# Two-layer block: gated LRU and Fourier mixing, then latent attention

A Trainium2 kernel in Tile, and a series of changes to it. Each change is traced through the code, then its result is given.

The kernel runs two residual layers over 256 context and 1024 latent positions. Layer 0 projects the modulated input through `in0`, runs a convolution and a two-way gated recurrence over eight channel blocks and a Fourier mixing over four, and ends in an output projection and `layer_norm`. Layer 1 forms normalised latents in `in1`, a gate, and attention with a maximum pass before the exponential. Most large matmuls use high and low F32R parts made by `split` and summed by three matmuls in PSUM. Side work, such as the conditioning units in `ada_work`, is emitted between the matmuls of larger loops by `spread`; semaphores derived from tile reads and writes, and from slot reuse, order the engines.

## The inputs

The reference program's inputs, by name, type and shape:

~~~text
x: float32 [1, 1024, 1024]
c: float32 [1, 1024]
ctx: float32 [1, 256, 1024]
c_ctx: float32 [1024]
ada_w: float32 [2, 1024, 3072]
ada_b: float32 [2, 3072]
ln_g: float32 [2, 1024]
ln_b: float32 [2, 1024]
w_in_rf: float32 [1, 1024, 3072]
conv_w: float32 [1, 4, 1024]
conv_b: float32 [1, 1024]
lru_gate_w: float32 [1, 2, 2, 16, 64, 64]
lru_gate_b: float32 [1, 2, 2, 1024]
lru_lambda: float32 [1, 2, 1024]
fnet_w: float32 [1, 4, 128, 128]
fnet_b: float32 [1, 512]
w_out_rf: float32 [1, 1536, 1024]
w_in_mla: float32 [1, 1024, 1440]
q_norm_g: float32 [1, 256]
kv_norm_g: float32 [1, 128]
w_uq: float32 [1, 256, 1536]
w_ukv: float32 [1, 128, 2048]
w_out_mla: float32 [1, 1024, 1024]
~~~

## The kernel

This version passes the check below. Parts that the changes do not touch are left out, as marked.

~~~python
from contextlib import ExitStack
import numpy as np
import concourse.bass as bass
import concourse.tile as tile
from concourse import mybir
F32 = mybir.dt.float32
F32R = mybir.dt.float32r
AF = mybir.ActivationFunctionType
ALU = mybir.AluOpType
AX = mybir.AxisListType
PSUM = bass.MemoryType.PSUM
DRAM = bass.MemoryType.DRAM
P = 128
D = 1024
NC = 256
NL = 1024
T = NC + NL
KT = D // P
NT = T // P
H = 16
ALPHA = 4.0 ** 0.25
SCALE = 96.0 ** -0.5
LN_EPS = 1e-6
RMS_EPS = 1e-6
PB = 4
WA = 6
CH3 = ((0, 512), (512, 512), (1024, 256))
def _body(ctx, tc, ap, out, dbg=None):
    nc = tc.nc
    V, S, G, TE = nc.vector, nc.scalar, nc.gpsimd, nc.tensor
    dbg = dbg or {}
    def load(o, i):
        nc.sync.dma_start(out=o, in_=i)
    def f(x):
        return x.bitcast(F32)
    def pool(name, bufs=1, space=None, side=None):
        st = ExitStack()
        kw = {} if space is None else {"space": space}
        if side:
            kw["side"] = side
        p = st.enter_context(tc.tile_pool(name=name, bufs=bufs, reuse_waits="tile", **kw))
        return p, st.close
    def copy(eng, o, i):
        if eng is S:
            S.copy(out=o, in_=i)
        else:
            eng.tensor_copy(out=o, in_=i)
    def split(hi, lo, src, eh, el):
        copy(eh, hi, src)
        el.tensor_tensor(out=lo, in0=src, in1=f(hi), op=ALU.subtract)
    def mm3(o, lh, ll, rh, rl, start, stop):
        TE.matmul(o, lh, rh, start=start, stop=False)
        TE.matmul(o, lh, rl, start=False, stop=False)
        TE.matmul(o, ll, rh, start=False, stop=stop)
    const, const_c = pool("const")
    dram = ctx.enter_context(tc.tile_pool(name="dram", bufs=1, space=DRAM))
    ident = const.tile([P, P], F32, name="ident")
    load(ident, ap["ident"])
    vec = const.tile([P, ap["vec"].shape[1]], F32, name="vec")
# ... lines 60 to 65 left out
    def vv(n, i=0, w=1):
        return vec[:, off[n] + i : off[n] + i + w]
    lam = vv("lam", 0, 16)
    vpos = const.tile([P, 16], F32, name="vpos")
    vneg = const.tile([P, 16], F32, name="vneg")
    sp_p, sp_c = pool("sp")
    t0 = sp_p.tile([P, 16], F32, name="sp0")
    t1 = sp_p.tile([P, 16], F32, name="sp1")
    t2 = sp_p.tile([P, 16], F32, name="sp2")
    V.tensor_scalar(out=t0, in0=lam, scalar1=-1.0, scalar2=None, op0=ALU.mult)
    V.tensor_tensor(out=t1, in0=lam, in1=t0, op=ALU.min)
    S.activation(out=t1, in_=t1, func=AF.Exp)
    V.tensor_scalar(out=t2, in0=t1, scalar1=2.0, scalar2=None, op0=ALU.add)
    V.reciprocal(out=t2, in_=t2)
    V.tensor_tensor(out=t1, in0=t1, in1=t2, op=ALU.mult)
    V.tensor_tensor(out=t2, in0=t1, in1=t1, op=ALU.mult)
    NS = 8
    V.tensor_scalar(out=vneg, in0=t2, scalar1=2.0 / (2 * NS + 1), scalar2=2.0 / (2 * NS - 1), op0=ALU.mult, op1=ALU.add)
    for k in range(NS - 2, -1, -1):
        V.tensor_tensor(out=vneg, in0=vneg, in1=t2, op=ALU.mult)
        V.tensor_scalar(out=vneg, in0=vneg, scalar1=2.0 / (2 * k + 1), scalar2=None, op0=ALU.add)
    V.tensor_tensor(out=vneg, in0=vneg, in1=t1, op=ALU.mult)
    V.tensor_scalar(out=t0, in0=t0, scalar1=0.0, scalar2=None, op0=ALU.max)
    V.tensor_tensor(out=vpos, in0=vneg, in1=t0, op=ALU.add)
    V.tensor_scalar(out=vneg, in0=vpos, scalar1=-8.0, scalar2=None, op0=ALU.mult)
    V.tensor_scalar(out=vpos, in0=vpos, scalar1=8.0, scalar2=None, op0=ALU.mult)
    sp_c()
    cw = const.tile([P, 512], F32, name="cw")
    sw = const.tile([P, 512], F32, name="sw")
    z_ps, z_psc = pool("z_ps", 2, space=PSUM)
    g_ps, g_psc = pool("g_ps", 2, space=PSUM)
    def gtile(nm):
        return g_ps.tile([P, 512], F32, tag="g", name=nm)
    cond = const.tile([P, KT, 32], F32, name="cond")
    V.memset(cond, 0.0)
    cnd = const.tile([P, KT, 2], F32, name="cnd")
    load(cnd, ap["cond"])
    sgc = const.tile([P, KT, 2], F32, name="sgc")
    S.activation(out=sgc, in_=cnd, func=AF.Sigmoid)
    V.tensor_tensor(out=cond[:, :, 0:2], in0=cnd, in1=sgc, op=ALU.mult)
    mod = const.tile([P, 2, 2, 16], F32, name="mod")
    gate_dr = dram.tile([2, 2, D], F32, name="gate_dr")
    ut_p, ut_c = pool("ut", side="left")
    uh = [ut_p.tile([P, T], F32R, name=f"uh{k}") for k in range(KT)]
    ul = [ut_p.tile([P, T], F32R, name=f"ul{k}") for k in range(KT)]
    w_p, w_c = pool("w0", 2, side="left")
    ada_p, ada_c = pool("ada", side="right")
    def ada_mm(acc, w, kt, start, stop):
        for j in range(4):
            TE.matmul(acc[32 * j : 32 * j + 32, :], cond[:, kt, :], w[:, 512 * j : 512 * j + 512],
                      start=start, stop=stop, tile_position=(0, 32 * j))
    def ada_units(src, row, nm):
        us = []
        for kt in range(KT):
            def u(kt=kt):
                w = aw_p.tile([P, 2048], F32, tag="adaw", name=f"adaw{nm}{kt}")
# ... lines 122 to 130 left out
    def ada_mod(l, row):
# ... lines 132 to 135 left out
        for m in range(2):
            V.tensor_tensor(out=mod[:, l, m, :].rearrange("p (j b) -> p j b", b=4),
                            in0=tr.rearrange("p b (j r) -> p j b r", r=32)[:, :, :, m],
                            in1=bias, op=ALU.add)
        V.tensor_scalar(out=mod[:, l, :, 8:16], in0=mod[:, l, :, 8:16], scalar1=1.0, scalar2=None, op0=ALU.add)
    def ada_gate(row):
        gb = ada_p.tile([P, 512], F32, name="adagb")
        load(gb, ap["adab_g"])
        V.tensor_tensor(out=row, in0=row, in1=gb, op=ALU.add)
        for l in range(2):
            for hf in range(2):
                j = 2 * l + hf
                load(gate_dr[l][:, 512 * hf : 512 * hf + 512], row[32 * j : 32 * j + 2, :])
    a0_p, a0_c = pool("adaw0", 8, side="right")
    fw = a0_p.tile([P, 512], F32, bufs=1, name="fw")
    dft = [a0_p.tile([P, P], F32, bufs=1, name=n) for n in ("cosd", "sind")]
    def ada_part(h):
        acc = gtile(f"ada0{h}")
        for kt in range(KT):
            w = a0_p.tile([P, 512], F32, tag="adaw", name=f"adaw0{h}{kt}")
# ... lines 156 to 159 left out
        row = a0_p.tile([P, P], F32, tag="row", bufs=2, name=f"adarow0{h}")
        V.tensor_copy(out=row, in_=acc[:, 0:P])
        tr = gtile(f"adatr0{h}")
        TE.transpose(tr[:, 0:P], row, ident)
        bias = vv("adab0", 0, 16).rearrange("p (s h i) -> p s h i", s=2, i=2)
        for m in range(2):
            V.tensor_tensor(out=mod[:, 0, m, :].rearrange("p (s h i) -> p s h i", s=2, i=2)[:, :, h, :],
                            in0=tr[:, 0:P].rearrange("p (s i r) -> p s i r", s=2, r=32)[:, :, :, m],
                            in1=bias[:, :, h, :], op=ALU.add)
        V.tensor_scalar(out=mod[:, 0, :, 8 + 2 * h : 10 + 2 * h], in0=mod[:, 0, :, 8 + 2 * h : 10 + 2 * h],
                        scalar1=1.0, scalar2=None, op0=ALU.add)
    xt_p, xt_c = pool("xt", 3, side="right")
    def u0(kt):
        x = xt_p.tile([P, T], F32, tag="xt", name=f"xt{kt}")
        load(x, ap["x_cm"][:, kt, :])
        for m, (a, b) in ((1, (0, NC)), (0, (NC, T))):
            V.tensor_scalar(out=x[:, a:b], in0=x[:, a:b], scalar1=mod[:, 0, m, 8 + kt : 9 + kt],
                            scalar2=mod[:, 0, m, kt : kt + 1], op0=ALU.mult, op1=ALU.add)
        split(uh[kt], ul[kt], x, S, V)
    def fold_dft():
        load(fw, ap["fw"])
        for d, n, o in zip(dft, ("cosd", "sind"), (cw, sw)):
            load(d, ap[n])
            ps = gtile(f"ps_{n}")
            TE.matmul(ps, d, fw, start=True, stop=True)
            S.copy(out=o, in_=ps)
    row1 = ada_p.tile([P, 512], F32, name="adarow1")
    rowg = ada_p.tile([P, 512], F32, name="adarowg")
    ada_work = ada_units(ap["ada_1"], row1, "m") + [lambda: ada_mod(1, row1)]
    ada_work += ada_units(ap["ada_g"], rowg, "g") + [lambda: ada_gate(rowg)]
    y_dr = dram.tile([12, P, T], F32, name="y_dr")
    def spread(work, n, i):
        return work[len(work) * i // n : len(work) * (i + 1) // n]
    def in0(m, work=()):
        wh, wl = ws.pop(m) if m in ws else w0_load(m)
        z = z_ps.tile([P, 1536], F32, tag="z", name=f"z{m}")
        for kt in range(KT):
            for wi, ui in ((wh, uh), (wh, ul), (wl, uh)):
                for a, n in CH3:
                    TE.matmul(z[:, a : a + n], wi[:, kt, :], ui[kt][:, a : a + n],
                              start=(kt == 0 and ui is uh and wi is wh),
                              stop=(kt == KT - 1 and wi is wl))
            for u in spread(work, KT, kt):
                u()
        return z
    def w0_load(m):
        w = w_p.tile([P, KT, P], F32, tag="w", name=f"w0_{m}")
        load(w, ap["w0"][m])
        wh = w_p.tile([P, KT, P], F32R, tag="wh", name=f"w0h_{m}")
        wl = w_p.tile([P, KT, P], F32R, tag="wl", name=f"w0l_{m}")
        split(wh, wl, w, V, G)
        return wh, wl
    ws = {}
    for h in range(4):
# ... lines 214 to 220 left out
    xt_c()
    a0_c()
    aw_p, aw_c = pool("adaw", 1, side="right")
    def silu_gate(m, p, work=()):
        z = in0(12 + m, work)
        sg = p.tile([P, T], F32, tag="sg", name=f"sg{m}")
        S.activation(out=sg, in_=z[:, :T], func=AF.Sigmoid)
        V.tensor_tensor(out=sg, in0=sg, in1=z[:, :T], op=ALU.mult)
        return sg
    def put(m, y):
        load(y_dr[m], y)
    lru, lru_c = pool("lru", side="right")
    def conv(j, work=()):
        z = in0(j, work)
        xc = lru.tile([P, T], F32, tag="xc", bufs=2, name=f"xc{j}")
        S.activation(out=xc, in_=z[:, :T], func=AF.Identity, scale=vv("convw", 4 * j + 1), bias=vv("convb", j))
        for k in (0, 2, 3):
            for s, e in ((0, NC), (NC, T)):
                lo, hi = max(s, s + 1 - k), min(e, e + 1 - k)
                V.scalar_tensor_tensor(out=xc[:, lo:hi], in0=z[:, lo + k - 1 : hi + k - 1],
                                       scalar=vv("convw", 4 * j + k), in1=xc[:, lo:hi], op0=ALU.mult, op1=ALU.add)
        gw = lru.tile([P, 4, P], F32, tag="gw", name=f"gw{j}")
        load(gw, ap["gw"][j])
        gh = lru.tile([P, 4, P], F32R, tag="gh", name=f"gh{j}")
        gl = lru.tile([P, 4, P], F32R, tag="gl", name=f"gl{j}")
        split(gh, gl, gw, V, G)
        xh = lru.tile([P, T], F32R, tag="xh", name=f"xh{j}")
        xl = lru.tile([P, T], F32R, tag="xl", name=f"xl{j}")
        split(xh, xl, xc, V, V)
        return xc, gh, gl, xh, xl
    def lt(nm):
        return lru.tile([P, T], F32, tag="lt", bufs=9, name=nm)
    def gate_units(j, c):
        xc, gh, gl, xh, xl = c
        gt = {}
        us = []
        for d in range(2):
            for g in range(2):
                for a, n in CH3:
                    def u(d=d, g=g, a=a, n=n):
                        if a == 0:
                            gt[d, g] = lt(f"gate{d}{g}_{j}")
                        ps = gtile(f"gps{j}{d}{g}{a}")
                        i = 2 * d + g
                        mm3(ps[:, :n], gh[:, i, :], gl[:, i, :], xh[:, a : a + n], xl[:, a : a + n], True, True)
                        S.activation(out=gt[d, g][:, a : a + n], in_=ps[:, :n], func=AF.Sigmoid, bias=vv("gateb", 4 * j + i))
                    us.append(u)
        return us, gt
    def lru_chain(j, xc, gt):
        hs = []
        th, aa = [], []
        for d in range(2):
            th.append(lt(f"th{d}_{j}"))
            S.activation(out=th[d], in_=gt[d, 0], func=AF.Tanh, scale=vpos[:, 8 * d + j : 8 * d + j + 1])
        for d in range(2):
            aa.append(lt(f"aa{d}_{j}"))
            S.activation(out=aa[d], in_=gt[d, 0], func=AF.Exp, scale=vneg[:, 8 * d + j : 8 * d + j + 1])
        for d in range(2):
            G.tensor_tensor(out=gt[d, 1], in0=gt[d, 1], in1=xc, op=ALU.mult)
        for d in range(2):
            S.activation(out=gt[d, 0], in_=aa[d], func=AF.Square)
            V.scalar_tensor_tensor(out=th[d], in0=gt[d, 0], scalar=1.0, in1=th[d], op0=ALU.add, op1=ALU.mult)
        for d in range(2):
            S.activation(out=th[d], in_=th[d], func=AF.Sqrt)
        for d in range(2):
            r, i, a, t = gt[d, 0], gt[d, 1], aa[d], th[d]
            V.tensor_tensor(out=i, in0=i, in1=t, op=ALU.mult)
            if d == 0:
                V.tensor_tensor_scan(out=r[:, 0:NC], data0=a[:, 0:NC], data1=i[:, 0:NC],
                                     initial=0.0, op0=ALU.mult, op1=ALU.add)
                V.tensor_tensor_scan(out=r[:, NC:T], data0=a[:, NC:T], data1=i[:, NC:T],
                                     initial=r[:, NC - 1 : NC], op0=ALU.mult, op1=ALU.add)
            else:
                c = slice(NC - 1, None, -1)
                l = slice(T - 1, NC - 1, -1)
                V.tensor_tensor_scan(out=r[:, c], data0=a[:, c], data1=i[:, c],
                                     initial=0.0, op0=ALU.mult, op1=ALU.add)
                V.tensor_tensor_scan(out=r[:, l], data0=a[:, l], data1=i[:, l],
                                     initial=r[:, 0:1], op0=ALU.mult, op1=ALU.add)
            hs.append(r)
        G.tensor_tensor(out=hs[0], in0=hs[0], in1=hs[1], op=ALU.add)
        if "hs" in dbg:
            load(dbg["hs"][j], hs[0])
        return hs[0]
    cv = conv(0)
    for j in range(8):
        us, gt = gate_units(j, cv)
        aw1 = spread(ada_work, 8, j)
        nxt = None
        if j + 1 < 8:
            nxt = conv(j + 1, us[:8] + aw1[:1] + us[8:])
            us = []
        if j + 1 < 8:
            h = lru_chain(j, cv[0], gt)
            sg = silu_gate(j, lru, aw1[1:])
        else:
            sg = silu_gate(j, lru, us + aw1)
            h = lru_chain(j, cv[0], gt)
        V.tensor_tensor(out=sg, in0=sg, in1=h, op=ALU.mult)
        put(j, sg)
        cv = nxt
    lru_c()
    aw_c()
# ... lines 324 to 326 left out
    fus = [ft_p.tile([P, T], F32, name=f"fu{i}") for i in range(2)]
    evs = ft_p.tile([P, 640], F32, name="ev")
    ods = ft_p.tile([P, 640], F32, name="od")
    fold = ft_p.tile([P, 4, 256], F32, name="fold")
    tabs = {}
    for n in ("cos_h", "cos_l", "sin_h", "sin_l"):
        t = ft_p.tile([P, 2, 2, 256], F32R, name=n)
        G.dma_start(out=t, in_=ap[n])
        tabs[n] = t
    tc_c = ft_p.tile([P, P], F32, name="cos_c")
    load(tc_c, ap["cos_c"])
    tc_s = ft_p.tile([P, P], F32, name="sin_c")
    load(tc_s, ap["sin_c"])
    alt = ft_p.tile([P, 256 + P], F32, name="alt")
    load(alt, ap["alt"])
    NLH, NCH = NL // 2, NC // 2
    def fourier(g, work=()):
# ... lines 344 to 360 left out
        mid = ft_p.tile([P, 4], F32, tag="mid", name=f"mid{g}")
        V.tensor_copy(out=mid[:, 0:1], in_=u[:, NCH : NCH + 1])
        V.tensor_copy(out=mid[:, 2:3], in_=ev[:, NCH + 256 : NCH + 257])
        for q, (s, n) in enumerate(((0, NC), (NC, NL))):
            pr = ft_p.tile([P, 2], F32, tag=f"pr{q}", name=f"pr{g}{q}")
# ... lines 366 to 368 left out
        fo = fo_p.tile([P, T], F32, tag=f"fo{g}", name=f"fo{g}")
        al = ft_p.tile([P, 256 + P], F32, tag="al", name=f"al{g}")
        oo = ft_p.tile([P, 256], F32, tag="oo", name=f"oo{g}")
        mo = ft_p.tile([P, 5], F32, tag="mo", name=f"mo{g}")
        cc = ft_p.tile([P, 2 * P], F32, tag="cc", name=f"cc{g}")
        hl = {}
        def channel(n, f0, wt):
            def run():
                aps = gtile(f"aps{g}{n}")
                for i in range(4):
                    TE.matmul(aps[:, P * i : P * i + P], fold[:, f0 + i // 2, P * (i % 2) : P * (i % 2) + P], wt, start=True, stop=True)
                hi = ft_p.tile([P, 512], F32R, tag=f"{n}h", name=f"{n}h{g}")
                lo = ft_p.tile([P, 512], F32R, tag=f"{n}l", name=f"{n}l{g}")
                split(hi, lo, aps, S, V)
                hl[n] = (hi, lo)
            return run
# ... lines 385 to 396 left out
        def ctx_out():
            pc = gtile(f"pc{g}")
            TE.matmul(pc[:, 0:P], cc[:, 0:P], tc_c, start=True, stop=True)
            TE.matmul(pc[:, P : 2 * P], cc[:, P : 2 * P], tc_s, start=True, stop=True)
            V.tensor_tensor(out=al[:, 256:], in0=al[:, 256:], in1=pc[:, 0:P], op=ALU.add)
            V.tensor_tensor(out=fo[:, 0:NCH], in0=al[:, 256:], in1=pc[:, P : 2 * P], op=ALU.subtract)
            V.tensor_tensor(out=fo[:, NC - 1 : NCH : -1], in0=al[:, 257:], in1=pc[:, P + 1 : 2 * P], op=ALU.add)
        def seq(n, tn, nm):
            o = gtile(f"{nm}{g}")
            hi, lo = hl[n]
            for e in range(2):
                for i in range(2):
                    c = slice(256 * e + P * i, 256 * e + P * i + P)
                    mm3(o[:, 256 * e : 256 * e + 256], hi[:, c], lo[:, c],
                        tabs[tn + "_h"][:, e, i, :], tabs[tn + "_l"][:, e, i, :], i == 0, i == 1)
            return o
        pes = {}
        def even():
            pes[0] = seq("a", "cos", "pe")
            V.tensor_tensor(out=al[:, 0:256], in0=al[:, 0:256], in1=pes[0][:, 0:256], op=ALU.add)
# ... lines 417 to 435 left out
    for g in range(4):
        sg = silu_gate(8 + g, fo_p, work)
        if g == 0:
            ft_c()
            wo_p, wo_c = pool("wo", 2, side="right")
            woh = [wo_p.tile([P, D], F32R, bufs=1, name=f"woh{k}") for k in range(WA)]
            wol = [wo_p.tile([P, D], F32R, bufs=1, name=f"wol{k}") for k in range(WA)]
# ... lines 443 to 445 left out
        def wo_load(k):
            r = w_p.tile([P, D], F32, tag="w", name=f"woraw{k}")
            load(r, ap["wo0"][:, k, :])
            split(woh[k], wol[k], r, S, V)
# ... lines 450 to 453 left out
    def y_load(t, p):
        yr = p.tile([P, 8, P], F32, tag="w" if p is w_p else "yr", name=f"yra{t}")
        load(yr, y_dr[0:8].rearrange("k p t -> p k t")[:, :, P * t : P * t + P])
        yh = wo_p.tile([P, 8, P], F32R, tag="yh", name=f"yha{t}")
        yl = wo_p.tile([P, 8, P], F32R, tag="yl", name=f"yla{t}")
        split(yh, yl, yr, S, G)
        ya[t] = (yh, yl)
# ... lines 461 to 468 left out
    nn = [n_p.tile([P, D], F32, name=f"n{t}") for t in range(NT)]
    raw_p, raw_c = pool("raw", 2, side="left")
    for k in range(WA, 12):
        r = raw_p.tile([P, D], F32, tag="raw", name=f"woraw{k}")
        load(r, ap["wo0"][:, k, :])
        woh.append(raw_p.tile([P, D], F32R, bufs=1, name=f"woh{k}"))
        wol.append(raw_p.tile([P, D], F32R, bufs=1, name=f"wol{k}"))
        split(woh[k], wol[k], r, S, V)
    gbc = [raw_p.tile([P, D], F32, bufs=1, name=f"gbc{m}") for m in range(2)]
    epsl = const.tile([P, 1], F32, name="epsl")
    V.memset(epsl, LN_EPS)
    y_ps, y_psc = pool("y_ps", 2, space=PSUM)
    n_dr = dram.tile([8, P, D], F32, name="n_dr")
    def layer_norm(h, o, p, nm):
        st = p.tile([P, 2, 6], F32, tag="st", name=f"st{nm}")
        for i in range(2):
            V.bn_stats(out=st[:, i, :], in_=h[:, 512 * i : 512 * i + 512])
        mv = p.tile([P, 2], F32, tag="mv", name=f"mv{nm}")
        V.bn_aggr(out=mv, in_=st.rearrange("p a b -> p (a b)"))
        rs = p.tile([P, 1], F32, tag="rs", name=f"rs{nm}")
# ... lines 489 to 491 left out
    for t in range(NT):
        m = 1 if t < 2 else 0
        if t not in ya:
            y_load(t, raw_p)
        yr = raw_p.tile([P, 4, P], F32, tag="yrb", bufs=1, name=f"yrb{t}")
        load(yr, y_dr[8:12].rearrange("k p t -> p k t")[:, :, P * t : P * t + P])
        yh = raw_p.tile([P, 4, P], F32R, tag="yh", name=f"yhb{t}")
        yl = raw_p.tile([P, 4, P], F32R, tag="yl", name=f"ylb{t}")
        split(yh, yl, yr, S, G)
        yhs, yls = ya.pop(t)
        yh = [yhs[:, k, :] for k in range(8)] + [yh[:, k, :] for k in range(4)]
# ... lines 503 to 506 left out
        x = raw_p.tile([P, D], F32, tag="xr", name=f"xr{t}")
        load(x, ap["x_tm"][t])
        ps = y_ps.tile([P, D], F32, tag="y", name=f"y{t}")
        for k in range(12):
            for a, b in ((yh, woh), (yh, wol), (yl, woh)):
                for hf in range(2):
                    TE.matmul(ps[:, 512 * hf : 512 * hf + 512], a[k], b[k][:, 512 * hf : 512 * hf + 512],
                              start=(k == 0 and a is yh and b is woh), stop=(k == 11 and a is yl))
        h = raw_p.tile([P, D], F32, tag="h", bufs=1, name=f"h{t}")
        V.tensor_tensor(out=h, in0=gbc[m], in1=ps, op=ALU.mult)
# ... lines 517 to 523 left out
    f1 = const.tile([P, 2, 2, 8], F32, name="f1")
# ... lines 525 to 528 left out
    sg_dr = dram.tile([8, P, NL], F32, name="sg_dr")
    o_dr = dram.tile([8, P, NL], F32, name="o_dr")
    lat_p, lat_c = pool("lat", side="right")
    qnh = [lat_p.tile([P, NL], F32R, name=f"qnh{k}") for k in range(2)]
    qnl = [lat_p.tile([P, NL], F32R, name=f"qnl{k}") for k in range(2)]
    kvh = lat_p.tile([P, T], F32R, name="kvh")
    kvl = lat_p.tile([P, T], F32R, name="kvl")
    u1_p, u1_c = pool("u1", side="right")
    kr_t = u1_p.tile([96, T], F32, name="kr_t")
    u1h = [u1_p.tile([P, NL], F32R, name=f"u1h{k}") for k in range(KT)]
    u1l = [u1_p.tile([P, NL], F32R, name=f"u1l{k}") for k in range(KT)]
    ub_p, ub_c = pool("ub", 4, side="right")
    def ub(nm):
        return ub_p.tile([P, 1024], F32R, tag="ub", name=nm)
    uchs = [ub(f"uch{i}").rearrange("p (k t) -> p k t", k=4) for i in range(2)]
    ucls = [ub(f"ucl{i}").rearrange("p (k t) -> p k t", k=4) for i in range(2)]
    uch = [uchs[k // 4][:, k % 4, :] for k in range(KT)]
    ucl = [ucls[k // 4][:, k % 4, :] for k in range(KT)]
    wgs = {}
    def wg_load(m, el):
        w = ub_p.tile([P, KT, P], F32, tag="wg", bufs=1, name=f"wg{m}")
        load(w, ap["w1g"][m])
        wh = ub(f"wgh{m}").rearrange("p (k c) -> p k c", k=KT)
        wl = ub(f"wgl{m}").rearrange("p (k c) -> p k c", k=KT)
        split(wh, wl, w, V, el)
        wgs[m] = (wh, wl)
    e_p, e_c = pool("e", 2, side="right")
    w1h = e_p.tile([P, KT, 416], F32R, bufs=1, name="w1h")
    w1l = e_p.tile([P, KT, 416], F32R, bufs=1, name="w1l")
    for k in range(KT):
        w1 = e_p.tile([P, 416], F32, tag="w1", bufs=4, name=f"w1_{k}")
        load(w1, ap["w1s"][:, k, :])
        split(w1h[:, k, :], w1l[:, k, :], w1, S if k % 2 else V, V if k % 2 else G)
    rope_c = e_p.tile([P, 8, 32], F32, bufs=1, name="rope_c")
    rope_s = e_p.tile([P, 8, 32], F32, bufs=1, name="rope_s")
    load(rope_c, ap["ropec_tm"])
    load(rope_s, ap["ropes_tm"])
    e_ps, e_psc = pool("e_ps", 2, space=PSUM)
    epsr = const.tile([P, 1], F32, name="epsr")
    V.memset(epsr, RMS_EPS)
    def u1_group(t0, nt):
        m = 1 if t0 < 2 else 0
        for k in range(KT):
            ps = e_ps.tile([P, 512], F32, tag="tr", bufs=3, name=f"tr{t0}{k}")
            n = P * nt
            for i in range(nt):
                TE.transpose(ps[:, P * i : P * i + P], nn[t0 + i][:, P * k : P * k + P], ident)
            tmp = e_p.tile([P, 512], F32, tag="u1f", bufs=3, name=f"u1f{t0}{k}")
            S.activation(out=tmp[:, :n], in_=ps[:, :n], func=AF.Identity,
                         scale=f1[:, m, 0, k : k + 1], bias=f1[:, m, 1, k : k + 1])
            if m:
                split(uch[k], ucl[k], tmp[:, :n], V, G)
            else:
                c = slice(P * (t0 - 2), P * (t0 - 2) + n)
                split(u1h[k][:, c], u1l[k][:, c], tmp[:, :n], V, G if k % 2 else V)
    qks = {}
    def in1(t):
        ps = e_ps.tile([P, 512], F32, tag="in1", name=f"in1_{t}")
        c0 = 0 if t >= 2 else 256 - 32
        for k in range(KT):
            if t < 2:
                a, b, tk = uch[k], ucl[k], slice(P * t, P * t + P)
            else:
                a, b, tk = u1h[k], u1l[k], slice(P * (t - 2), P * (t - 2) + P)
            mm3(ps[:, c0:416], a[:, tk], b[:, tk], w1h[:, k, c0:], w1l[:, k, c0:], k == 0, k == KT - 1)
        qk = e_p.tile([P, 416], F32, tag="qk", name=f"qk{t}")
        st = e_p.tile([P, 2, 6], F32, tag="st", name=f"rst{t}")
        mv = e_p.tile([P, 2, 2], F32, tag="mv", name=f"rmv{t}")
        rs = e_p.tile([P, 2], F32, tag="rs", name=f"rrs{t}")
        parts = ((0, 0, 256), (1, 256, 384)) if t >= 2 else ((1, 256, 384),)
        for i, a, b in parts:
            V.bn_stats(out=st[:, i, :], in_=ps[:, a:b])
            V.bn_aggr(out=mv[:, i, :], in_=st[:, i, :])
            V.scalar_tensor_tensor(out=rs[:, i : i + 1], in0=mv[:, i, 0:1], scalar=mv[:, i, 0:1], in1=mv[:, i, 1:2],
                                   op0=ALU.mult, op1=ALU.add)
        i0 = parts[0][0]
        S.activation(out=rs[:, i0:2], in_=rs[:, i0:2], func=AF.Sqrt, bias=epsr)
        V.reciprocal(out=rs[:, i0:2], in_=rs[:, i0:2])
        for i, a, b in parts:
            V.tensor_scalar(out=qk[:, a:b], in0=ps[:, a:b], scalar1=rs[:, i : i + 1], scalar2=None, op0=ALU.mult)
        if t < 2:
            V.tensor_copy(out=qk[:, 384:416], in_=ps[:, 384:416])
        else:
            kr = e_p.tile([P, 32], F32, tag="kr", name=f"kr{t}")
            V.tensor_copy(out=kr, in_=ps[:, 384:416])
            t1 = e_p.tile([P, 32], F32, tag="krt", name=f"krt{t}")
            k4 = kr.rearrange("p (a h r) -> p a h r", a=2, h=2)
            t4 = t1.rearrange("p (a h r) -> p a h r", a=2, h=2)
            s4 = rope_s[:, t - 2, :].rearrange("p (a h r) -> p a h r", a=2, h=2)
            for hf in range(2):
                G.tensor_tensor(out=t4[:, :, hf, :], in0=k4[:, :, 1 - hf, :], in1=s4[:, :, hf, :], op=ALU.mult)
            G.tensor_tensor(out=kr, in0=kr, in1=rope_c[:, t - 2, :], op=ALU.mult)
            G.tensor_tensor(out=qk[:, 384:416], in0=kr, in1=t1, op=ALU.add)
        qks[t] = qk
    def trq(t):
        qk = qks.pop(t)
        pt = e_ps.tile([P, 512], F32, tag="trq", name=f"trq{t}")
        tk = slice(P * t, P * t + P)
        if t >= 2:
            tl = slice(P * (t - 2), P * (t - 2) + P)
            for i in range(2):
                TE.transpose(pt[:, P * i : P * i + P], qk[:, P * i : P * i + P], ident)
        TE.transpose(pt[:, 256:384], qk[:, 256:384], ident)
        TE.transpose(pt[0:96, 384:512], qk[:, 320:416], ident)
        if t >= 2:
            for i in range(2):
                split(qnh[i][:, tl], qnl[i][:, tl], pt[:, P * i : P * i + P], S, V)
        split(kvh[:, tk], kvl[:, tk], pt[:, 256:384], S, V)
        S.copy(out=kr_t[64:96, tk], in_=pt[64:96, 384:512])
    u1_group(0, 2)
    u1_group(2, 4)
    for t in range(NT):
        if t == 4:
            u1_group(6, 4)
        if t == 6:
            wg_load(0, G)
        in1(t)
        if t:
            trq(t - 1)
    trq(NT - 1)
    e_c()
    n_c()
    e_psc()
    s_ps, s_psc = pool("s_ps", 4, space=PSUM)
    m_ps, m_psc = pool("m_ps", 2, space=PSUM)
    Qh, Ql, Kh, Kl = {}, {}, {}, {}
    def slots(p, i0):
        for i in (i0, i0 + 1):
            Qh[i] = p.tile([97, NL], F32R, name=f"Qh{i}")
            Ql[i] = p.tile([96, NL], F32R, name=f"Ql{i}")
            Kh[i] = p.tile([97, T], F32R, name=f"Kh{i}")
            Kl[i] = p.tile([96, T], F32R, name=f"Kl{i}")
            if i == 0:
                for t in range(NT):
                    G.tensor_copy(out=Kh[0][96:97, P * t : P * t + P], in_=one)
                S.copy(out=Kh[0][64:96, :], in_=kr_t[64:96, :])
                V.tensor_tensor(out=Kl[0][64:96, :], in0=kr_t[64:96, :], in1=f(Kh[0])[64:96, :], op=ALU.subtract)
            else:
                e = G if i == 1 else V
                e.tensor_copy(out=Kh[i][64:97, :], in_=f(Kh[0])[64:97, :])
                e.tensor_copy(out=Kl[i][64:96, :], in_=f(Kl[0])[64:96, :])
    pr_p, pr_c = pool("prep", side="left")
    one = pr_p.tile([1, P], F32, name="one")
    V.memset(one, 1.0)
    vt = {0: pr_p.tile([P, NT, 256], F32, name="v_even")}
# ... lines 674 to 676 left out
    def prep_quad(q):
        w = pr_p.tile([P, 2, 3, P], F32, tag="wq", name=f"wq{q}")
        load(w, ap["wq"][q])
        wh = pr_p.tile([P, 2, 3, P], F32R, tag="wqh", name=f"wqh{q}")
        wl = pr_p.tile([P, 2, 3, P], F32R, tag="wql", name=f"wql{q}")
        u = pr_p.tile([P, 512], F32, tag="wk", name=f"wk{q}")
        load(u, ap["wkv"][q])
        kh = pr_p.tile([P, 512], F32R, tag="wkh", name=f"wkh{q}")
        kl = pr_p.tile([P, 512], F32R, tag="wkl", name=f"wkl{q}")
        roth = pr_p.tile([P, NL], F32R, tag="roth", name=f"roth{q}")
        rotl = pr_p.tile([P, NL], F32R, tag="rotl", name=f"rotl{q}")
        quad[q] = [wh, wl, kh, kl, roth, rotl, None]
        def weights():
            for k in range(2):
                V.tensor_scalar(out=w[:, k, :, :], in0=w[:, k, :, :], scalar1=vv("qng", k), scalar2=None, op0=ALU.mult)
            split(wh, wl, w, V, G)
            V.tensor_scalar(out=u, in0=u, scalar1=vv("kvng"), scalar2=None, op0=ALU.mult)
            split(kh, kl, u, V, G)
        st = {}
        def ra(hf):
            def run():
                c = slice(512 * hf, 512 * hf + 512)
                pa = m_ps.tile([P, 512], F32, tag="m", name=f"pra{q}{hf}")
                for k in range(2):
                    mm3(pa, wh[:, k, 2, :], wl[:, k, 2, :], qnh[k][:, c], qnl[k][:, c], k == 0, k == 1)
                rc = pr_p.tile([P, 512], F32, tag="rc", name=f"rc{q}{hf}")
                load(rc, ap["ropec_cm"][:, c])
                rs = pr_p.tile([P, 512], F32, tag="rs", name=f"rs{q}{hf}")
                load(rs, ap["ropes_cm"][:, c])
                st[hf] = pr_p.tile([P, 512], F32, tag="rot", name=f"rot{q}{hf}")
# ... lines 707 to 709 left out
                V.tensor_tensor(out=st[hf], in0=st[hf], in1=rc, op=ALU.add)
                split(roth[:, c], rotl[:, c], st[hf], V, V)
            return run
        return [(weights, 1.0), (ra(0), 4.0), (ra(1), 4.0)]
    def prep_v(q):
        kh, kl = quad[q][2:4]
        def run(t):
            def r():
                quad[q][6] = vt[q % 2]
                pv = m_ps.tile([P, 512], F32, tag="m", name=f"pv{q}{t}")
                for i in range(2):
                    c = slice(P * (t + i), P * (t + i) + P)
                    mm3(pv[:, 256 * i : 256 * i + 256], kvh[:, c], kvl[:, c], kh[:, 256:512], kl[:, 256:512], True, True)
                S.copy(out=quad[q][6][:, t : t + 2, :].rearrange("p a b -> p (a b)"), in_=pv)
            return r
        return [(run(t), 0.8) for t in range(0, NT, 2)]
    def prep_pair(p):
        q, i = divmod(p, 2)
        wh, wl, kh, kl, roth, rotl, v = quad[q]
        sl = [2 * (p % 2), 2 * (p % 2) + 1]
        def qn(hf):
            def run():
                c = slice(512 * hf, 512 * hf + 512)
                pq = m_ps.tile([P, 512], F32, tag="m", name=f"pq{p}{hf}")
                for k in range(2):
                    mm3(pq, wh[:, k, i, :], wl[:, k, i, :], qnh[k][:, c], qnl[k][:, c], k == 0, k == 1)
                for a in range(2):
                    split(Qh[sl[a]][0:64, c], Ql[sl[a]][0:64, c], pq[64 * a : 64 * a + 64, :], S, V)
            return run
        def qr():
            for a in range(2):
                g = slice(64 * i + 32 * a, 64 * i + 32 * a + 32)
                V.tensor_copy(out=Qh[sl[a]][64:96, :], in_=f(roth)[g, :])
                V.tensor_copy(out=Ql[sl[a]][64:96, :], in_=f(rotl)[g, :])
        def kn(a0, n):
            def run():
                pk = m_ps.tile([P, 512], F32, tag="m", name=f"pk{p}{a0}")
                mm3(pk[:, :n], kh[:, P * i : P * i + P], kl[:, P * i : P * i + P], kvh[:, a0 : a0 + n], kvl[:, a0 : a0 + n], True, True)
                for a in range(2):
                    split(Kh[sl[a]][0:64, a0 : a0 + n], Kl[sl[a]][0:64, a0 : a0 + n], pk[64 * a : 64 * a + 64, :n], S, V)
            return run
        return [(kn(a0, n), 1.3) for a0, n in CH3] + [(qn(0), 1.5), (qr, 2.2), (qn(1), 1.5)]
    def max_pass(p):
        nm = pr_p.tile([P, 2, 8], F32, tag="nm", bufs=2, name=f"nm{p}")
        def unit(a, t):
            def run():
                s = 2 * (p % 2) + a
                m3 = pr_p.tile([P, 3], F32, tag="m3", bufs=3, name=f"m3{p}{a}{t}")
                for i, (a0, n) in enumerate(CH3):
                    ps = m_ps.tile([P, 512], F32, tag="m", name=f"mx{p}{a}{t}{i}")
                    TE.matmul(ps[:, :n], Qh[s][0:96, P * t : P * t + P], Kh[s][0:96, a0 : a0 + n], start=True, stop=True)
                    V.tensor_reduce(out=m3[:, i : i + 1], in_=ps[:, :n], axis=AX.X, op=ALU.max)
                V.tensor_reduce(out=nm[:, a, t : t + 1], in_=m3, axis=AX.X, op=ALU.max)
            return run
        def rows():
            pt = m_ps.tile([P, 512], F32, tag="m", name=f"mt{p}")
            TE.transpose(pt[0:16, 0:P], nm.rearrange("p a t -> p (a t)"), ident)
            row = pr_p.tile([16, P], F32R, tag="mrow", name=f"mrow{p}")
            V.tensor_scalar(out=row, in0=pt[0:16, 0:P], scalar1=-1.0, scalar2=None, op0=ALU.mult)
            for a in range(2):
                s = 2 * (p % 2) + a
                G.dma_start(out=Qh[s][96:97, :], in_=row[8 * a : 8 * a + 8, :])
        return [(unit(a, t), 2.0) for t in range(8) for a in range(2)] + [(rows, 0.5)]
    wait = [(lambda: None, 0.0)] * 4
    work = prep_quad(0)
    work = work[:1] + wait + work[1:] + prep_pair(0) + max_pass(0) + prep_v(0)
    step = 0
    for m in range(8):
        if m + 1 < 8:
            wg_load(m + 1, G)
        wh, wl = wgs.pop(m)
        for q in range(2):
            ps = s_ps.tile([P, 512], F32, tag="s", name=f"in1g{m}{q}")
            c = slice(512 * q, 512 * q + 512)
            for k in range(KT):
                mm3(ps, wh[:, k, :], wl[:, k, :], u1h[k][:, c], u1l[k][:, c], k == 0, k == KT - 1)
                for u, _ in spread(work, 128, step):
                    u()
                step += 1
            sg = eg_p.tile([P, 512], F32, tag="sg1", name=f"sg1_{m}{q}")
            S.activation(out=sg, in_=ps, func=AF.Sigmoid)
            V.tensor_tensor(out=sg, in0=sg, in1=ps, op=ALU.mult)
            load(sg_dr[m][:, c], sg)
    eg_c()
    ub_c()
    u1_c()
    at, at_c = pool("at", side="right")
    o_ps, o_psc = pool("o_ps", 1, space=PSUM)
    slots(at, 2)
    ones = at.tile([P, 64], F32, name="ones")
    V.memset(ones, 1.0)
    def attend(p, hf, kt, st):
# ... lines 802 to 804 left out
        if kt == 0:
            st["sg"] = at.tile([P, 512], F32, tag="sgt", bufs=2, name=f"sgt{p}{hf}")
            load(st["sg"], sg_dr[p][:, c])
            st["o"] = o_ps.tile([P, 512], F32, tag="o", name=f"po{p}{hf}")
            st["ra"] = [at.tile([P, 512], F32, tag=f"ra{a}", bufs=2, name=f"ra{p}{hf}{a}") for a in range(2)]
            st["e"] = []
        es = []
        for a in range(2):
            s = 2 * (p % 2) + a
            ps = s_ps.tile([P, 512], F32, tag="s", name=f"s{p}{hf}{kt}{a}")
# ... lines 815 to 817 left out
            e = at.tile([P, 512], F32, tag=f"p{a}", bufs=PB, name=f"p{p}{hf}{kt}{a}")
            S.activation(out=e, in_=ps, func=AF.Exp, scale=SCALE)
            es.append(e)
            if kt:
                ra = st["ra"][a]
                G.tensor_tensor(out=ra, in0=st["e"][0][a] if kt == 1 else ra, in1=e, op=ALU.add)
        st["e"].append(es)
        def pv(k):
            for a in range(2):
                TE.matmul(st["o"][64 * a : 64 * a + 64, :], quad[q][6][:, k, 128 * i + 64 * a : 128 * i + 64 * a + 64],
                          st["e"][k][a], start=(k == 0), stop=(k == NT - 1), tile_position=(0, 64 * a))
        if kt:
            pv(kt - 1)
        if kt == NT - 1:
            pv(kt)
            st["osb"] = at.tile([P, 512], F32, tag="osb", bufs=2, name=f"osb{p}{hf}")
            S.copy(out=st["osb"], in_=st["o"])
    def finish(p, hf, st):
        c = slice(512 * hf, 512 * hf + 512)
        def rows():
            st["rp"] = o_ps.tile([P, 512], F32, tag="r", name=f"rp{p}{hf}")
            for a in range(2):
                TE.matmul(st["rp"][64 * a : 64 * a + 64, :], ones, st["ra"][a], start=True, stop=True, tile_position=(0, 64 * a))
            st["ri"] = at.tile([P, 512], F32, tag="ri", name=f"ri{p}{hf}")
            V.tensor_tensor(out=st["sg"], in0=st["sg"], in1=st["osb"], op=ALU.mult)
        def piece(b):
            def run():
                d = slice(P * b, P * b + P)
                V.reciprocal(out=st["ri"][:, d], in_=st["rp"][:, d])
            return run
        def last():
            V.tensor_tensor(out=st["sg"], in0=st["ri"], in1=st["sg"], op=ALU.mult)
            load(o_dr[p][:, c], st["sg"])
        return [rows] + [piece(b) for b in range(4)] + [last]
    vt[1] = at.tile([P, NT, 256], F32, name="v_odd")
    tail = []
    for p in range(8):
# ... lines 855 to 867 left out
        else:
            pr_c()
            f1_p, f1_c = pool("fin1", 2, side="left")
            w1o = [f1_p.tile([P, D], F32R, bufs=1, name=f"w1oh{k}") for k in range(8)]
            w1p = [f1_p.tile([P, D], F32R, bufs=1, name=f"w1ol{k}") for k in range(8)]
            g1 = at.tile([P, D], F32, name="g1bc")
            def wo1_load(k):
                def run():
                    if k == 0:
                        load(g1, gate_dr[1][0:1, :].to_broadcast([P, D]))
                    r = f1_p.tile([P, D], F32, tag="raw", name=f"w1oraw{k}")
                    load(r, ap["wo1"][:, k, :])
                    V.tensor_tensor(out=r, in0=r, in1=g1, op=ALU.mult)
                    split(w1o[k], w1p[k], r, V, V)
                return run
            for k in range(8):
# ... lines 884 to 899 left out
    o_psc()
    m_psc()
    s_psc()
    fp, fc = pool("fin", 2, side="right")
    ln1 = fp.tile([P, 2, D], F32, bufs=1, name="ln1")
    ln0 = fp.tile([P, 2, D], F32, bufs=1, name="ln0")
    f_ps, f_psc = pool("f_ps", 3, space=PSUM)
    for t in range(8):
        orw = f1_p.tile([P, 8, P], F32, tag="raw", name=f"orw{t}")
        load(orw, o_dr.rearrange("k p t -> p k t")[:, :, P * t : P * t + P])
        op = f1_p if t == 0 else fp
        oh = op.tile([P, 8, P], F32R, tag="oh", bufs=1 if t == 0 else 2, name=f"oh{t}")
        ol = op.tile([P, 8, P], F32R, tag="ol", bufs=1 if t == 0 else 2, name=f"ol{t}")
        split(oh, ol, orw, S, V)
        x = fp.tile([P, D], F32, tag="hres", name=f"hres{t}")
        load(x, n_dr[t])
# ... lines 916 to 921 left out
        ps = f_ps.tile([P, D], F32, tag="y", name=f"yf{t}")
        h = fp.tile([P, D], F32, tag="h", name=f"hf{t}")
        st = fp.tile([P, 2, 6], F32, tag="st", name=f"stb{t}")
# ... lines 925 to 934 left out
        mv = fp.tile([P, 2], F32, tag="mv", name=f"mvb{t}")
        V.bn_aggr(out=mv, in_=st.rearrange("p a b -> p (a b)"))
        rs = fp.tile([P, 1], F32, tag="rs", name=f"rsb{t}")
# ... lines 938 to 949 left out
VEC = (("lam", 16), ("adab0", 16), ("adab1", 16), ("convw", 32), ("convb", 8), ("gateb", 32), ("fnetb", 4),
       ("lng", 8), ("lnb", 8), ("qng", 2), ("kvng", 1))
def _round12(x):
    b = np.ascontiguousarray(x, np.float32).view(np.uint32).astype(np.uint64)
    b = (b + 0x7FF + ((b >> 12) & 1)) & 0xFFFFF000
    return b.astype(np.uint32).view(np.float32)
def _constants():
# ... lines 957 to 960 left out
    def seq(n):
        i = np.arange(n // 2)
        ph = 2 * np.pi * ((i[:, None] * i[None, :]) % n) / n
        s = (n * P) ** -0.5
        return np.cos(ph) * s, np.sin(ph) * s
# ... lines 966 to 973 left out
    c["alt"] = np.tile(alt.astype(np.float32), (P, 1))
# ... lines 975 to 982 left out
    c["ropec_cm"] = np.ascontiguousarray(np.tile(rc.T, (4, 1)))
    c["ropes_cm"] = np.ascontiguousarray(np.tile(rs.T, (4, 1)))
# ... lines 985 to 988 left out
    def cm(v):
        return np.asarray(v).reshape(-1, P).T
# ... lines 991 to 1034 left out
def kernel(**inputs):
# ... lines 1036 to 1040 left out
    for n, v in arrays.items():
        feed[f"in_{n}"] = v
        aps[n] = nc.dram_tensor(f"in_{n}", v.shape, mybir.dt.from_np(v.dtype), kind="ExternalInput").ap()
    out = nc.dram_tensor("out_0", (1, NL, D), F32, kind="ExternalOutput").ap()
# ... lines 1045 to 1049 left out
~~~

## The check

Each version is built for the chip and then run in the instruction-level simulator with its race detector on. The run must end, and the outputs must be finite and agree with the reference within bounds. A version can fail by a data race (a PSUM bank conflict among them), a semaphore race, a deadlock, NaN or inf, wrong values, a read of memory that it has not written, or a refusal by the build. The simulator fills memory that was never written with NaN and refuses most reads of bytes that still belong to an earlier tile. Tile gives a tile its slot at its first write; tiles of one tag take their slots in the order in which the code first writes them, while other ready work may be reordered; a deadlock over slots is found when the kernel is built.

## Change 1, to the kernel above

~~~diff
--- before.py
+++ after.py
@@ -24,6 +24,8 @@
 RMS_EPS = 1e-6
 PB = 4
 WA = 6
+MB = 3
+SB = 4
 CH3 = ((0, 512), (512, 512), (1024, 256))
 def _body(ctx, tc, ap, out, dbg=None):
     nc = tc.nc
@@ -221,9 +223,10 @@
     xt_c()
     a0_c()
     aw_p, aw_c = pool("adaw", 1, side="right")
+    lru = None
     def silu_gate(m, p, work=()):
         z = in0(12 + m, work)
-        sg = p.tile([P, T], F32, tag="sg", name=f"sg{m}")
+        sg = p.tile([P, T], F32, tag="sg", bufs=2 if p is lru else 1, name=f"sg{m}")
         S.activation(out=sg, in_=z[:, :T], func=AF.Sigmoid)
         V.tensor_tensor(out=sg, in0=sg, in1=z[:, :T], op=ALU.mult)
         return sg
@@ -302,19 +305,20 @@
         if "hs" in dbg:
             load(dbg["hs"][j], hs[0])
         return hs[0]
+    aw1 = spread(ada_work, 8, 0)
     cv = conv(0)
+    sg0 = silu_gate(0, lru, aw1[:1])
+    nop = lambda: None
     for j in range(8):
         us, gt = gate_units(j, cv)
-        aw1 = spread(ada_work, 8, j)
-        nxt = None
-        if j + 1 < 8:
-            nxt = conv(j + 1, us[:8] + aw1[:1] + us[8:])
-            us = []
-        if j + 1 < 8:
+        a1 = spread(ada_work, 8, j) if j else aw1[1:]
+        if j < 7:
+            pad = [nop] * 8 if j == 1 else []
+            nxt = conv(j + 1, pad + us[:8] + a1[:1] + us[8:])
             h = lru_chain(j, cv[0], gt)
-            sg = silu_gate(j, lru, aw1[1:])
+            sg = silu_gate(j, lru, a1[1:]) if j else sg0
         else:
-            sg = silu_gate(j, lru, us + aw1)
+            sg = silu_gate(j, lru, us + a1)
             h = lru_chain(j, cv[0], gt)
         V.tensor_tensor(out=sg, in0=sg, in1=h, op=ALU.mult)
         put(j, sg)
@@ -545,12 +549,12 @@
     uch = [uchs[k // 4][:, k % 4, :] for k in range(KT)]
     ucl = [ucls[k // 4][:, k % 4, :] for k in range(KT)]
     wgs = {}
-    def wg_load(m, el):
+    def wg_load(m, eh, el):
         w = ub_p.tile([P, KT, P], F32, tag="wg", bufs=1, name=f"wg{m}")
         load(w, ap["w1g"][m])
         wh = ub(f"wgh{m}").rearrange("p (k c) -> p k c", k=KT)
         wl = ub(f"wgl{m}").rearrange("p (k c) -> p k c", k=KT)
-        split(wh, wl, w, V, el)
+        split(wh, wl, w, eh, el)
         wgs[m] = (wh, wl)
     e_p, e_c = pool("e", 2, side="right")
     w1h = e_p.tile([P, KT, 416], F32R, bufs=1, name="w1h")
@@ -564,12 +568,13 @@
     load(rope_c, ap["ropec_tm"])
     load(rope_s, ap["ropes_tm"])
     e_ps, e_psc = pool("e_ps", 2, space=PSUM)
+    t_ps, t_psc = pool("t_ps", 4, space=PSUM)
     epsr = const.tile([P, 1], F32, name="epsr")
     V.memset(epsr, RMS_EPS)
     def u1_group(t0, nt):
         m = 1 if t0 < 2 else 0
         for k in range(KT):
-            ps = e_ps.tile([P, 512], F32, tag="tr", bufs=3, name=f"tr{t0}{k}")
+            ps = t_ps.tile([P, 512], F32, tag="tr", name=f"tr{t0}{k}")
             n = P * nt
             for i in range(nt):
                 TE.transpose(ps[:, P * i : P * i + P], nn[t0 + i][:, P * k : P * k + P], ident)
@@ -577,7 +582,7 @@
             S.activation(out=tmp[:, :n], in_=ps[:, :n], func=AF.Identity,
                          scale=f1[:, m, 0, k : k + 1], bias=f1[:, m, 1, k : k + 1])
             if m:
-                split(uch[k], ucl[k], tmp[:, :n], V, G)
+                split(uch[k], ucl[k], tmp[:, :n], V, V)
             else:
                 c = slice(P * (t0 - 2), P * (t0 - 2) + n)
                 split(u1h[k][:, c], u1l[k][:, c], tmp[:, :n], V, G if k % 2 else V)
@@ -641,16 +646,17 @@
         if t == 4:
             u1_group(6, 4)
         if t == 6:
-            wg_load(0, G)
+            wg_load(0, G, G)
         in1(t)
         if t:
             trq(t - 1)
     trq(NT - 1)
     e_c()
     n_c()
+    t_psc()
     e_psc()
-    s_ps, s_psc = pool("s_ps", 4, space=PSUM)
-    m_ps, m_psc = pool("m_ps", 2, space=PSUM)
+    s_ps, s_psc = pool("s_ps", SB, space=PSUM)
+    m_ps, m_psc = pool("m_ps", MB, space=PSUM)
     Qh, Ql, Kh, Kl = {}, {}, {}, {}
     def slots(p, i0):
         for i in (i0, i0 + 1):
@@ -776,7 +782,7 @@
     step = 0
     for m in range(8):
         if m + 1 < 8:
-            wg_load(m + 1, G)
+            wg_load(m + 1, G if m == 0 else S, G)
         wh, wl = wgs.pop(m)
         for q in range(2):
             ps = s_ps.tile([P, 512], F32, tag="s", name=f"in1g{m}{q}")
@@ -835,7 +841,7 @@
     def finish(p, hf, st):
         c = slice(512 * hf, 512 * hf + 512)
         def rows():
-            st["rp"] = o_ps.tile([P, 512], F32, tag="r", name=f"rp{p}{hf}")
+            st["rp"] = m_ps.tile([P, 512], F32, tag="m", name=f"rp{p}{hf}")
             for a in range(2):
                 TE.matmul(st["rp"][64 * a : 64 * a + 64, :], ones, st["ra"][a], start=True, stop=True, tile_position=(0, 64 * a))
             st["ri"] = at.tile([P, 512], F32, tag="ri", name=f"ri{p}{hf}")
~~~

This change moves the first `silu_gate` ahead of the `lru` loop and redistributes `ada_work`, gives `tr` its own pool `t_ps`, gives `m_ps` a third buffer and `sg` a second one in `lru`, moves `rp` into `m_ps`, and reassigns some split engines. Two things are to be checked: whether every unit of `ada_work` still runs exactly once and in order, and whether `rp` holds its `m` slot until every `piece` has read it without blocking that ring.

`ada_units` builds one unit per `kt` in `range(KT)`, so `ada_work` has 8 + 1 + 8 + 1 = 18 entries and `spread(ada_work, 8, 0)` is entries 0 and 1. `silu_gate(0, lru, aw1[:1])` emits entry 0 before the loop. At `j` = 0, `conv(1, ...)` emits entry 1 through `a1[:1]`, and `a1[1:]` is empty, so using `sg0` drops nothing. For `j` = 1 to 7 the slices are 2–3, 4–5, 6–8, 9–10, 11–12, 13–14 and 15–17. `conv` takes the first of each and `silu_gate` the rest; at `j` = 7 `silu_gate` takes all three. The `nop` entries only shift positions. Each unit runs once, in order.

`rp` is 512 fp32, one bank, written by two matmuls in `rows` and read by four `V.reciprocal` pieces of 128 columns. Its slot is freed after the fourth. A piece needs those matmuls and `ri`, but no further `m` slot. The tiles `pv`, `pq` and `pk` are read inside the closure that fills them, and slots come from the free ones, so two of three keep turning. The banks are 4 + 3 + 1 = 8, and before that `in1`, `trq` and `tr` take 2 + 2 + 4 = 8. The reassigned splits read and write SBUF tiles alone, so `G` meets no PSUM operand in them.

Verdict: it passes the check.

Result: the version passed the check.

## Change 2, on top of change 1

~~~diff
--- before.py
+++ after.py
@@ -574,7 +574,7 @@
     def u1_group(t0, nt):
         m = 1 if t0 < 2 else 0
         for k in range(KT):
-            ps = t_ps.tile([P, 512], F32, tag="tr", name=f"tr{t0}{k}")
+            ps = e_ps.tile([P, 512], F32, tag="tr", bufs=3, name=f"tr{t0}{k}")
             n = P * nt
             for i in range(nt):
                 TE.transpose(ps[:, P * i : P * i + P], nn[t0 + i][:, P * k : P * k + P], ident)
@@ -582,7 +582,7 @@
             S.activation(out=tmp[:, :n], in_=ps[:, :n], func=AF.Identity,
                          scale=f1[:, m, 0, k : k + 1], bias=f1[:, m, 1, k : k + 1])
             if m:
-                split(uch[k], ucl[k], tmp[:, :n], V, V)
+                split(uch[k], ucl[k], tmp[:, :n], V, G)
             else:
                 c = slice(P * (t0 - 2), P * (t0 - 2) + n)
                 split(u1h[k][:, c], u1l[k][:, c], tmp[:, :n], V, G if k % 2 else V)
~~~

This change allocates the `tr` tiles of `u1_group` from `e_ps` with three buffers instead of from `t_ps`, and gives the low half of the `uch`/`ucl` split to `G`. Two things are to be checked: whether `e_ps` and the still-opened `t_ps` together build within the eight PSUM banks, and whether every operand that `G` touches in that split lies in SBUF and is ordered with its neighbours.

`e_ps` now serves three tags: `tr` with `bufs=3`, and `in1` and `trq` with the pool's two each. Every tile is `[P, 512]` F32, 2 KiB per partition, so one bank, and the total is 7. `t_ps` is still opened, but no line takes a tile from it; slots belong to tags, so it adds none. `t_psc()` still precedes `e_psc()`, the reverse of the opening order. A `tr` tile is filled by `nt` transposes and read by one `S.activation`, so three slots turn with `k`.

The changed split runs only for `u1_group(0, 2)`, eight times on 256 columns. `V` copies `tmp` into `uch[k]`; `G` reads `tmp` and `f(uch[k])` and writes `ucl[k]`. `tmp` comes from `e_p` and the others from `ub_p`, all SBUF. The Trainium skill's page "PSUM — Partial Sum Buffer" bars GpSimd from PSUM, and here only `S` reads `ps`.

The read of `uch[k]` makes `G` wait for `V`. `S` refills a `u1f` slot only after both have read it. `in1(0)` and `in1(1)` read both halves afterwards, and `wg_load(0, G, G)` follows at `t == 6`.

Verdict: it passes the check.

Result: the version passed the check.

## Change 3, on top of change 1

~~~diff
--- before.py
+++ after.py
@@ -554,7 +554,7 @@
         load(w, ap["w1g"][m])
         wh = ub(f"wgh{m}").rearrange("p (k c) -> p k c", k=KT)
         wl = ub(f"wgl{m}").rearrange("p (k c) -> p k c", k=KT)
-        split(wh, wl, w, eh, el)
+        split(wh, wl, w, V, el)
         wgs[m] = (wh, wl)
     e_p, e_c = pool("e", 2, side="right")
     w1h = e_p.tile([P, KT, 416], F32R, bufs=1, name="w1h")
~~~

This change makes `wg_load` copy the high part of each weight on `V` for every call, whatever engine is passed as `eh`, and leaves the low part on `el`. Two things are to be checked: whether `wh` and `wl` get their `ub` slots in an order that lets `V` advance past each wait, and whether the subtraction on `el` sees the finished `wh`.

The `ub` ring has four slots, first filled by `uchs` and `ucls`. `wgh0`, `wgl0`, `wgh1` and `wgl1` reuse those slots, whose last readers are the matmuls of `in1(1)`, emitted before `t == 6`. From then on `wgh{m+1}` needs a slot of pair `m` − 1. The `V` copy stands at the top of iteration `m`, and the matmuls reading pair `m` − 1 stand in iteration `m` − 1. Those matmuls need `s` and `m` slots that `S` and `V` free by instructions also emitted earlier. While `V` waits, `TE` has everything it needs to finish, so `V` advances. `wl` takes its slot next, under the same condition.

`split` emits `copy(eh, hi, src)` first and then `el.tensor_tensor`, which reads `f(hi)`, a bitcast of the same tile. With `V` writing and `G` reading, that read carries a semaphore wait on the copy. Every call passes `G` as `el`. The raw tile `w` has `bufs=1`, so its next load waits for both readers.

The Trainium skill's page "SBUF — State Buffer" describes the port pair that `V` and `G` share as an exclusive lock. It can delay `G`, but it changes no value.

Verdict: it passes the check.

Result: the version passed the check.

## Change 4, on top of change 1

~~~diff
--- before.py
+++ after.py
@@ -311,7 +311,7 @@
     nop = lambda: None
     for j in range(8):
         us, gt = gate_units(j, cv)
-        a1 = spread(ada_work, 8, j) if j else aw1[1:]
+        a1 = spread(ada_work, 8, j) if j else aw1[:1]
         if j < 7:
             pad = [nop] * 8 if j == 1 else []
             nxt = conv(j + 1, pad + us[:8] + a1[:1] + us[8:])
~~~

This change makes the first iteration of the `lru` loop take `aw1[:1]` rather than `aw1[1:]` as `a1`, while `silu_gate(0, lru, aw1[:1])` stays as it is. Two things are to be checked: whether the slices handed to `silu_gate` and `conv` together run each unit of `aw1` exactly once, and whether the accumulation behind `row1` contains every `kt` term when `ada_mod` uses it.

`ada_work` has 8 + 1 + 8 + 1 = 18 entries, so `aw1` holds entries 0 and 1, the units for `kt` = 0 and `kt` = 1. `silu_gate(0, lru, aw1[:1])` emits entry 0. At `j` = 0, `a1` is now `aw1[:1]`, so `conv(1, ...)` emits entry 0 again through `a1[:1]`. At `j` = 0 the branch takes `sg0` and calls no `silu_gate`. From `j` = 1 on the slices start at entry 2. Entry 0 therefore runs twice and entry 1 never.

The units that feed `row1` are `kt` = 0, 0, 2, 3, 4, 5, 6, 7, and then `ada_mod(1, row1)` runs at `j` = 3. Whether the second `kt` = 0 restarts the sum or adds its product again, the product of `cond[:, 1, :]` with its 128 rows of weights is absent. Unit 0 still comes first, so nothing unwritten is read, and the repeated unit gives its slots back like any other.

`ada_mod` writes `mod[:, 1, m, :]` for both `m`, the shift and scale of layer 1 for all 1024 channels. Each lacks one of its eight terms. The values stay finite, and the second layer is computed from a wrong modulation at every position.

Verdict: it gives wrong values.

Result: the version gave wrong values.

~~~text
output 0 (1, 1024, 1024): relative error 6.795e-01 (under 2e-2 is asked for); farthest at (0, 282, 494): 3.405862808227539 for -6.291574001312256
~~~
